# A change to a kernel

A Trainium2 kernel in Tile for eight cores. Each change is traced through the code before it is run; then its result is given, and at the end why.

## The inputs

From the reference program:

~~~python
D_MODEL = 1024
BATCH = 1
SEQ = 1024
DEPTH = 2
HEAD_DIM = 128
HEADS_PER_GROUP = 4
ATT_PATTERNS = ((128, 1), (512, 4), (2048, 16))
N_GROUPS = 3
N_ATT_HEADS = N_GROUPS * HEADS_PER_GROUP
ATT_QKV_WIDTH = N_ATT_HEADS * HEAD_DIM
ATT_OUT_WIDTH = HEADS_PER_GROUP * HEAD_DIM
ATT_BLOCK = 64
NEG_INF = -1e30
LRU_WIDTH = D_MODEL
LRU_BLOCKS = 4
LRU_BLOCK_WIDTH = LRU_WIDTH // LRU_BLOCKS
CONV_WIDTH = 4
CONV_LEFT = 2
RG_C = 8.0
NORM_EPS = 1e-6
IN_WIDTH = 3 * ATT_QKV_WIDTH + ATT_OUT_WIDTH + 2 * LRU_WIDTH + 2 * D_MODEL
kernel_name = "hybrid_dilated_attn_rglru_encoder"
_drawn_inputs = setup_float32
def setup_float32(seed: int = 0) -> dict:
    key = jax.random.key(0)
    ks = jax.random.split(key, 16)
    f32 = jnp.float32
    nrm = lambda k, shp, scale: jax.random.normal(k, shp, f32) * scale
    a_init = jax.random.uniform(ks[11], (DEPTH, 2, LRU_WIDTH), f32, 0.9, 0.999)
    p0 = a_init ** (1.0 / RG_C)
    return {
        "x": nrm(ks[0], (BATCH, SEQ, D_MODEL), 1.0),
        "norm_g": 1.0 + nrm(ks[1], (DEPTH, D_MODEL), 0.1),
        "w_in": nrm(ks[2], (DEPTH, D_MODEL, IN_WIDTH), D_MODEL ** -0.5),
        "b_gate": nrm(ks[3], (DEPTH, 2 * D_MODEL), 0.1),
        "conv_w": nrm(ks[4], (DEPTH, CONV_WIDTH, LRU_WIDTH), CONV_WIDTH ** -0.5),
        "conv_b": nrm(ks[5], (DEPTH, LRU_WIDTH), 0.05),
        "rg_w_a": nrm(ks[6], (DEPTH, 2, LRU_BLOCKS, LRU_BLOCK_WIDTH, LRU_BLOCK_WIDTH), LRU_BLOCK_WIDTH ** -0.5),
        "rg_b_a": nrm(ks[7], (DEPTH, 2, LRU_WIDTH), 0.1),
        "rg_w_x": nrm(ks[8], (DEPTH, 2, LRU_BLOCKS, LRU_BLOCK_WIDTH, LRU_BLOCK_WIDTH), LRU_BLOCK_WIDTH ** -0.5),
        "rg_b_x": nrm(ks[9], (DEPTH, 2, LRU_WIDTH), 0.1),
        "rg_lam": jnp.log(p0) - jnp.log1p(-p0),
        "w_o_att": nrm(ks[12], (DEPTH, ATT_OUT_WIDTH, D_MODEL), ATT_OUT_WIDTH ** -0.5),
        "w_o_lru": nrm(ks[13], (DEPTH, LRU_WIDTH, D_MODEL), LRU_WIDTH ** -0.5),
        "w_out": nrm(ks[14], (DEPTH, D_MODEL, D_MODEL), D_MODEL ** -0.5),
        "final_g": 1.0 + nrm(ks[15], (D_MODEL,), 0.1),
    }
def setup_float32(seed=0):
    import zlib
    import numpy as np
    out = dict(_drawn_inputs(seed))
    spreads = {}
    factors = {'rg_b_a': 5.793, 'rg_b_x': 3.164}
    for name, (base, spread) in spreads.items():
        noise = np.random.default_rng([zlib.crc32(name.encode()), seed]).standard_normal(out[name].shape)
        drawn = base * np.exp(spread * noise) if base else spread * noise
        out[name] = __import__('jax').numpy.asarray(drawn.astype(out[name].dtype))
    for name, factor in factors.items():
        out[name] = (out[name] * factor).astype(out[name].dtype)
    return out
def setup_inputs():
    return {k: jnp.asarray(v).astype(jnp.bfloat16) for k, v in setup_float32(0).items()}
~~~

## The kernel

This version passes the check below. Parts that the changes do not touch are left out, as marked.

~~~python
import numpy as np
import ml_dtypes
import concourse.bass as bass
from concourse import mybir
from concourse.libnrt import PhysicalAddress, get_dma_mask_from_physical, logical_to_physical_core_id
AF = mybir.ActivationFunctionType
ALU = mybir.AluOpType
BF = mybir.dt.bfloat16
F32 = mybir.dt.float32
GROUPS = [list(range(8))]
S = 1024
D = 1024
MASKED = 1e30
PIECES = ((0,), (1,), (2, 3), (4, 5), (6, 7))
WHERE = {k: (i, j) for i, ks in enumerate(PIECES) for j, k in enumerate(ks)}
CQ, CK, CV, CGA, CXL, CGL, CGT = 0, 1536, 3072, 4608, 5120, 6144, 7168
def input_shard_spec():
    return {"x": (None, ("core_a", "core_b", "hbm"), None)}
def _dist_tables():
    out = np.full((2, 128, 2048), MASKED, np.float32)
    i = np.arange(128)[:, None]
    for p in range(2):
        t = out[p]
        band = lambda d, u: np.where(np.abs(d) <= 64, u * np.abs(d), MASKED)
        for r in range(2):
            j = np.arange(256)[None, :]
            jq = 2 * i + r
            t[:, 512 * r : 512 * r + 256] = band(2 * (j - jq), 1)
            t[:, 512 * r + 256 : 512 * r + 512] = band(2 * (j - jq) + 1 - 2 * p, 1)
            for s in range(2):
                jh = (256 if s == 0 else -32) + np.arange(32)[None, :]
                o = 1024 + 64 * (2 * s + r)
                t[:, o : o + 32] = band(2 * (jh - jq), 1)
                t[:, o + 32 : o + 64] = band(2 * (jh - jq) + 1 - 2 * p, 1)
        for s in range(2):
            ik = (128 if s == 0 else -64) + np.arange(64)[None, :]
            t[:, 1280 + 64 * s : 1344 + 64 * s] = band(ik - i, 4)
            d2 = np.abs(np.arange(256)[None, :] - 128 * s - i)
            t[:, 1536 + 256 * s : 1792 + 256 * s] = np.where(d2 % 4 == 0, 4 * d2, MASKED)
        t[:, 1408:1536] = band(np.arange(128)[None, :] - i, 4)
    return out.astype(ml_dtypes.bfloat16)
def _slope_table():
    out = np.zeros((8, 128, 4), np.float32)
    for c in range(8):
        for g in range(3):
            out[c, :, g] = -(2.0 ** (-8.0 * (g * 4 + c // 2 + 1) / 12.0))
    return out
def kernel(tc, ins, outs):
    nc = tc.nc
    with (
        tc.sbuf_pool(name="const", bufs=1) as cp,
        tc.sbuf_pool(name="wts", bufs=1) as wp,
        tc.sbuf_pool(name="act", bufs=1) as ap,
        tc.psum_pool(name="ps", bufs=1) as pp,
    ):
        _body(tc, nc, ins, outs, cp, wp, ap, pp)
def _body(tc, nc, ins, outs, cp, wp, ap, pp):
    V, A, G, T, SP = nc.vector, nc.scalar, nc.gpsimd, nc.tensor, nc.sync
# ... lines 59 to 62 left out
    def edge(later, earlier, sync=False):
        kind = mybir.DependencyClass.Sync if sync else mybir.DependencyClass.NoSync
        tc.add_manual_dep(later.ins, earlier.ins.name, mybir.DependencyInfo(kind, mybir.DependencyReason.DATA), reason="order")
    def order(*seq):
        for a, b in zip(seq, seq[1:]):
            edge(b, a)
    def pj(shape=(128, 512), dt=F32):
        return pp.tile(list(shape), dt, name="pj", tag="pj", bufs=4)
    xT = cp.tile([128, 8, 128], BF, name="xT")
    x1 = cp.tile([128, 8, 128], BF, name="x1")
    xb = ap.tile([128, 1024], BF, name="xb", tag="P", bufs=2)
    A.dma_start(out=xb[:], in_=ins["x"][0, :, :])
    ident = cp.tile([128, 128], BF, name="ident")
    A.dma_start(out=ident[:], in_=ident_d[:, :])
    prow = cp.tile([128, 128], BF, name="prow")
# ... lines 78 to 93 left out
    def load(**kw):
        ld = SP.dma_start(**kw)
        if late[0] is not None:
            edge(ld, late[0], sync=True)
        if depth[0] and len(chain) >= depth[0]:
            edge(ld, chain[-depth[0]], sync=True)
        chain.append(ld)
    r0 = 0
    rows = {}
    def load_rows(key, src, n, eng=None):
        nonlocal r0
        if eng is None:
            load(out=prow[r0 : r0 + n, :], in_=src)
        else:
            eng.dma_start(out=prow[r0 : r0 + n, :], in_=src)
        rows[key] = r0
        r0 += n
    load_rows("ng", ins["norm_g"][:, :].rearrange("l (k p) -> (l k) p", p=128), 16, A)
    prm = cp.tile([128, 128], F32, name="prm")
    W = [dict(), dict()]
    def ldw(l, key, col, bufs=2):
        t = wp.tile([128, 8, 128], BF, name="w_" + key, tag="w_" + key, bufs=1)
        load(out=t[:], in_=w_in[l, :, col].rearrange("(k p) f -> p k f", p=128))
        W[l][key] = t
    def load_first(l):
        ldw(l, "xo", bass.ds(own + CXL, 128))
        ldw(l, "gl", bass.ds(own + CGL, 128))
        if l == 0:
            load_rows("cwo", ins["conv_w"][:, :, bass.ds(own, 128)].rearrange("l j c -> (l j) c"), 8)
            load_rows("cbo", ins["conv_b"][:, bass.ds(own, 128)], 2)
            load_rows("ba", ins["rg_b_a"][:, :, bass.ds(own, 128)].rearrange("l j c -> (l j) c"), 4)
            load_rows("bx", ins["rg_b_x"][:, :, bass.ds(own, 128)].rearrange("l j c -> (l j) c"), 4)
            load_rows("lam", ins["rg_lam"][:, :, bass.ds(own, 128)].rearrange("l j c -> (l j) c"), 4)
            load_rows("bgo", ins["b_gate"][:, bass.ds(own, 128)], 2)
            load_rows("bgl", ins["b_gate"][:, bass.ds(own + 1024, 128)], 2)
    def load_local(l):
        ldw(l, "k0", bass.ds(hoff + CK, 128))
        ldw(l, "v0", bass.ds(hoff + CV, 128))
    def load_mid(l):
        ldw(l, "q0", bass.ds(hoff + CQ, 128))
        ldw(l, "ga", bass.ds(hoff + CGA, 128))
        lw = wp.tile([128, 2, 2, 2, 128], BF, name="w_lru", tag="w_lru", bufs=1)
        for m, key in enumerate(("rg_w_a", "rg_w_x")):
            for hf, ro in enumerate((ownc, othc)):
                load(
                    out=lw[:, m, :, hf, :],
                    in_=ins[key][l, :, :, :, bass.ds(ownc, 128)]
                    .rearrange("d n p c -> (n p) d c")[bass.ds(blk + ro, 128), :, :],
                )
        W[l]["lru"] = lw
    def load_more(l):
        ldw(l, "k1", bass.ds(hoff + (CK + 512), 128))
        ldw(l, "q1", bass.ds(hoff + (CQ + 512), 128))
        ldw(l, "k2", bass.ds(hoff + (CK + 1024), 128))
    def load_rest(l):
        ldw(l, "q2", bass.ds(hoff + (CQ + 1024), 128))
        t = wp.tile([128, 8, 256], BF, name="w_v12", tag="w_v12", bufs=1)
        for g in range(2):
            load(
                out=t[:, :, g * 128 : g * 128 + 128],
                in_=w_in[l, :, bass.ds(hoff + (CV + 512 + 512 * g), 128)].rearrange("(k p) f -> p k f", p=128),
            )
        W[l]["v12"] = t
        ldw(l, "gt0", bass.ds(own + CGT, 128))
        ldw(l, "gt1", bass.ds(own + (CGT + 1024), 128))
    def load_big(l):
        for key, nm, n in (("ol", "w_o_lru", 8), ("oa", "w_o_att", 4), ("out", "w_out", 8)):
            t = wp.tile([128, n, 1024], BF, name="w_" + key, tag="w_" + key, bufs=1)
            for c in range(n // 2):
                load(out=t[:, 2 * c : 2 * c + 2, :],
                     in_=ins[nm][l, c * 256 : c * 256 + 256, :].rearrange("(k p) f -> p k f", p=128))
            W[l][key] = t
    load_first(0)
    bias = cp.tile([128, 4, 1024], F32, name="bias")
    dist = ap.tile([128, 2048], BF, name="dist", tag="z", bufs=2)
    slope = cp.tile([128, 4], F32, name="slope")
    def tables(s_, act):
        done = []
        def put(s_, r_, c0, n, o, g):
            dst, src = bias[:, 2 * s_ + r_, c0 : c0 + n], dist[:, o : o + n]
            if act:
                done.append(A.activation(out=dst, in_=src, func=AF.Copy, scale=slope[:, g : g + 1]))
            else:
                done.append(G.tensor_scalar(out=dst, in0=src, scalar1=slope[:, g : g + 1], scalar2=1.0, op0=ALU.mult, op1=ALU.mult))
        for r_ in range(2):
            put(s_, r_, 0, 512, 512 * r_, 0)
            put(s_, r_, 512, 64, 1024 + 64 * (2 * s_ + r_), 0)
            put(s_, r_, 576, 64, 1280 + 64 * s_, 1)
            put(s_, r_, 640, 128, 1408, 1)
            put(s_, r_, 768, 256, 1536 + 256 * s_, 2)
        return done
    hident = cp.tile([128, 128], BF, name="hident")
    halve = V.tensor_scalar(out=hident[:], in0=ident[:], scalar1=0.5, scalar2=None, op0=ALU.mult)
    dident = cp.tile([128, 128], BF, name="dident")
    psel = cp.tile([128, 32], F32, name="psel")
    pick = [V.tensor_tensor(out=psel[:], in0=ident[:, 0:32], in1=ident[:, 32:64], op=ALU.add)]
    for c in (2, 3):
        pick.append(V.tensor_tensor(out=psel[:], in0=psel[:], in1=ident[:, 32 * c : 32 * c + 32], op=ALU.add))
    double = V.tensor_scalar(out=dident[:], in0=ident[:], scalar1=2.0, scalar2=None, op0=ALU.mult)
    cst = cp.tile([128, 4], F32, name="cst")
# ... lines 194 to 197 left out
    ones = cp.tile([128, 128], BF, name="ones")
    V.memset(ones[:], 1.0)
    idle = ap.tile([128, 512], BF, name="idle", tag="xl", bufs=1)
    V.memset(idle[:], 0.0)
    warm = pp.tile([128, 512], F32, name="warm", tag="sc", bufs=2)
    for _ in range(5):
        T.matmul(warm[:], lhsT=idle[:, 0:128], rhs=idle[:], start=True, stop=True)
    ng = cp.tile([128, 16], F32, name="ng")
    pst = pj((128, 128), BF)
    T.transpose(pst[:, 0:16], prow[0:16, :], ident[0:16, 0:16])
    V.tensor_copy(out=ng[:], in_=pst[:, 0:16])
    A.preload_act_table_set("natural_log_exp_and_others")
    snts = []
    def send_piece(l, pc, src):
        ks = PIECES[pc]
        n = len(ks)
        xo = ap.tile([128, n, 128], BF, name="xo%d" % pc, tag="xo%d" % pc, bufs=1)
        snt = V.tensor_tensor(out=xo[:], in0=src,
                        in1=ng[:, 8 * l + ks[0] : 8 * l + ks[0] + n].unsqueeze(2).to_broadcast([128, n, 128]), op=ALU.mult)
        snts.append(snt)
        if l == 0 and pc == 0:
            for pid_ in pids:
                edge(snt, pid_)
        return xo
    def rstd_row(sq, behind=None):
        ps = pp.tile([128, 128], F32, name="rs", tag="sc", bufs=2)
        for k in range(8):
            mm = T.matmul(ps[:], lhsT=ones[:], rhs=sq[:, k, :], start=(k == 0), stop=(k == 7))
            if k == 0 and behind is not None:
                edge(mm, behind)
        rsb = ap.tile([128, 128], F32, name="rsb", tag="rsb", bufs=1)
        A.activation(out=rsb[:], in_=ps[:], func=AF.Ln, bias=cst[:, 2:3])
        A.activation(out=rsb[:], in_=rsb[:], func=AF.Exp, scale=-0.5)
        return rsb
    def gather(snd, sq, first):
        NP = len(PIECES)
        ev = [ap.tile([128, 8, len(ks), 128], BF, name="ev%d" % pc, tag="ev%d" % pc, bufs=1) for pc, ks in enumerate(PIECES)]
        evr = ap.tile([128, 8, 128], F32, name="evr", tag="gs", bufs=1)
        with tc.collective(replica_groups=GROUPS, shared_outs=[e[:] for e in ev] + [evr[:]], sems=NP + 1) as cc:
            def piece(pc):
                return cc.remote_dma_broadcast_einops(ev[pc][:], snd[pc][:], remote_sem=cc.sems[pc], repeat="R p k t -> S p R k t")
# ... lines 239 to 247 left out
        return ev, evr, trig
    def pair_send(src, dst):
        with tc.collective(replica_groups=GROUPS, shared_outs=[dst[:]], sems=1, alternate_barrier_sems=True) as cc:
            n = 0
            for arm in tc.SwitchCoreId([mybir.EngineType.Pool], n=128):
                peer = arm.logical ^ 1
                pa = PhysicalAddress.from_phys(logical_to_physical_core_id(peer, arm.node_id_4, trn_type="TRN2"))
                mask = get_dma_mask_from_physical(arm.pa.phys, pa.phys)
                n = bin(mask).count("1")
                cc.remote_dma(dst[:], src[:], remote_sem=cc.sems[0], pid=pa.pnc, routing_id=pa.rid, dma_engine_mask=mask)
            cc.wait_inc(cc.sems[0], n, acquire=[dst[:]])
    def a2a(src, dst, pat="R p S f -> S p R f"):
        with tc.collective(replica_groups=GROUPS, shared_outs=[dst[:]], sems=1) as cc:
            inc = cc.remote_dma_broadcast_einops(dst[:], src[:], remote_sem=cc.sems[0], rearrange=pat)
            cc.wait_inc(cc.sems[0], inc, acquire=[dst[:]])
            return cc.last_trigger
    def params(behind):
        pst = pp.tile([128, 128], BF, name="pst", tag="sc", bufs=2)
        edge(T.transpose(pst[:], prow[:], ident[:]), behind)
        first = V.tensor_copy(out=prm[:], in_=pst[:])
        hb = cp.tile([128, 128], F32, name="hb")
        rest = [V.tensor_scalar(out=hb[:], in0=prm[:], scalar1=0.5, scalar2=None, op0=ALU.mult)]
        lam = rows["lam"]
        sp4 = cp.tile([128, 8], F32, name="sp4")
        A.activation(out=sp4[:, 0:4], in_=prm[:, lam : lam + 4], func=AF.Abs)
        A.activation(out=sp4[:, 0:4], in_=sp4[:, 0:4], func=AF.Exp, scale=-1.0)
        A.activation(out=sp4[:, 0:4], in_=sp4[:, 0:4], func=AF.Ln, bias=1.0)
        rest.append(V.tensor_scalar(out=sp4[:, 4:8], in0=prm[:, lam : lam + 4], scalar1=-1.0, scalar2=0.0, op0=ALU.mult, op1=ALU.max))
        rest.append(V.tensor_add(out=sp4[:, 0:4], in0=sp4[:, 0:4], in1=sp4[:, 4:8]))
        rest.append(V.tensor_scalar(out=sp4[:, 0:4], in0=sp4[:, 0:4], scalar1=-4.0, scalar2=None, op0=ALU.mult))
        return hb, sp4, first, rest
    fg = cp.tile([128, 256], BF, name="fg")
    hb = sp4 = None
    pids = []
    for eng, par in ((V, vpar), (G, gpar)):
        scr = cp.tile([128, 2], F32, name="scr%d" % len(pids))
# ... lines 284 to 286 left out
    sq0 = ap.tile([128, 8, 128], BF, name="sq0", tag="junk", bufs=1)
    for pc, ks in enumerate(PIECES):
        n = len(ks)
        pt = pj((128, n, 128), BF)
# ... lines 291 to 299 left out
        A.activation(out=sq0[:, ks[0] : ks[0] + n, :], in_=pt[:], func=AF.Square, scale=1.0 / 32.0)
        A.copy(out=xT[:, ks[0] : ks[0] + n, :], in_=pt[:])
    for _ in range(4):
        wm = T.matmul(warm[:], lhsT=idle[:, 0:128], rhs=idle[:], start=True, stop=True)
        edge(wm, tp)
    for l in range(2):
        w = W[l]
        ps4 = [pj() for _ in range(4)]
        def piece_in(ev, steps):
            for pc, key in steps:
                for nh in range(2):
                    for k in PIECES[pc]:
                        mm = T.matmul(ps4[nh if key == "xo" else 2 + nh][:], lhsT=w[key][:, k, :],
                                      rhs=ev[pc][:, 4 * nh : 4 * nh + 4, WHERE[k][1], :], start=(k == 0), stop=(k == 7))
            return mm
# ... lines 315 to 327 left out
        def full_k(wt, nh, k, ps):
            return T.matmul(ps[:], lhsT=wt[:, k, :], rhs=ev[WHERE[k][0]][:, 4 * nh : 4 * nh + 4, WHERE[k][1], :], start=(k == 0), stop=(k == 7))
        def full(wt, nh, ps):
            for k in range(8):
                full_k(wt, nh, k, ps)
# ... lines 333 to 339 left out
        mm = piece_in(ev, ((0, "gl"), (1, "xo"), (1, "gl"), (2, "xo"), (3, "xo"), (2, "gl")))
# ... lines 341 to 343 left out
        xp = [ap.tile([128, len(ks), 512], BF, name="xp%d" % pc, tag="xp%d" % pc, bufs=1) for pc, ks in enumerate(PIECES)]
# ... lines 345 to 354 left out
        gr = ap.tile([128, 1024], BF, name="gr", tag="h0", bufs=1)
        for nh in range(2):
            rawg.append(A.copy(out=gr[:, 512 * nh : 512 * nh + 512], in_=ps4[2 + nh][:]))
            grs = G.tensor_tensor(out=gr[:, 512 * nh : 512 * nh + 512], in0=gr[:, 512 * nh : 512 * nh + 512], in1=rsf[:, 512 * nh : 512 * nh + 512], op=ALU.mult)
        def half(wt, ps, behind=None):
            for k in range(8):
                mm = T.matmul(ps[:], lhsT=wt[:, k, :], rhs=xp[WHERE[k][0]][:, WHERE[k][1], :], start=(k == 0), stop=(k == 7))
                if k == 0 and behind is not None:
                    edge(mm, behind)
            return mm
        xl = ap.tile([128, 1028], BF, name="xl", tag="xl", bufs=1)
# ... lines 366 to 370 left out
        xc = ap.tile([128, 1024], BF, name="xc", tag="xc", bufs=1)
        xco = ap.tile([128, 1024], BF, name="xco", tag="xco", bufs=1)
        cw = rows["cwo"] + 4 * l
        cb = rows["cbo"] + l
        acc = ap.tile([128, 1024], F32, name="cacc", tag="cacc", bufs=1)
# ... lines 376 to 386 left out
        sg = ap.tile([128, 1024], BF, name="sg", tag="sg", bufs=1)
        for nh in range(2):
            th = ap.tile([128, 512], BF, name="th", tag="th", bufs=2)
# ... lines 390 to 392 left out
        qT = ap.tile([128, 3, 2, 256], BF, name="qT", tag="qT", bufs=1)
        kv = ap.tile([128, 1024], BF, name="kv", tag="kv", bufs=1)
        kvo = ap.tile([128, 1024], BF, name="kvo", tag="kvo", bufs=1)
        kp = ap.tile([128, 2, 2, 256], BF, name="kp", tag="kp", bufs=1)
        v12 = ap.tile([128, 2, 2, 256], BF, name="v12", tag="v12", bufs=1)
        vc = ap.tile([128, 2, 2, 128], BF, name="vc", tag="vc", bufs=1)
        ps = pj()
        half(w["k0"], ps)
        rawk = A.copy(out=kv[:, 0:512], in_=ps[:])
        ps = pj((128, 4, 128))
# ... lines 403 to 407 left out
        if l == 0:
            order(rawk, *tables(0, True))
# ... lines 410 to 418 left out
        if l == 0:
            order(scale, *tables(1, False))
        q0mm = []
        def qproj(g):
            ps = pj()
            mm = half(w["q%d" % g], ps, v0mm)
            if g == 0:
                q0mm.append(mm)
            if g == 2:
                return A.activation(out=qT[:, g].rearrange("d r i -> d i r"), in_=ps[:].rearrange("d (i r) -> d i r", r=2),
                                    func=AF.Copy, scale=128.0 ** -0.5)
            return V.tensor_scalar(out=qT[:, g].rearrange("d r i -> d i r"), in0=ps[:].rearrange("d (i r) -> d i r", r=2),
                            scalar1=128.0 ** -0.5, scalar2=None, op0=ALU.mult)
        def kproj(g):
            ps = pj()
            half(w["k%d" % g], ps)
            return V.tensor_copy(out=kp[:, g - 1].rearrange("d r i -> d i r"), in_=ps[:].rearrange("d (i r) -> d i r", r=2))
        evq0 = qproj(0)
        tanhs = []
        sa = ap.tile([128, 2, 256], BF, name="sa", tag="sa", bufs=1)
        ps = pj()
        half(w["ga"], ps, q0mm[0])
        th = ap.tile([128, 512], BF, name="th", tag="th", bufs=2)
        tanhs.append(A.activation(out=th[:], in_=ps[:], func=AF.Tanh, scale=0.5))
        for scale in scales:
            edge(scale, tanhs[0])
        asilu = V.scalar_tensor_tensor(out=sa[:].rearrange("d r i -> d i r"), in0=th[:].rearrange("d (i r) -> d i r", r=2), scalar=1.0,
                               in1=ps[:].rearrange("d (i r) -> d i r", r=2), op0=ALU.add, op1=ALU.mult)
        hs = []
        tr = {}
        for m in range(2):
            for d in range(2):
                t = ap.tile([128, 1024], BF if m else F32, name="t%d%d" % (m, d), tag="t%d%d" % (m, d), bufs=1)
# ... lines 452 to 467 left out
        evv = []
        for r in range(2):
            ps = pj((128, 2, 256))
            for c in range(2):
                for k in range(8):
                    vmm = T.matmul(ps[:, c, :], lhsT=xp[WHERE[k][0]][:, WHERE[k][1], 256 * c + r : 256 * c + r + 255 : 2], rhs=w["v12"][:, k, :],
                             start=(k == 0), stop=(k == 7))
            evv.append(A.copy(out=v12[:, r], in_=ps[:]))
# ... lines 476 to 484 left out
        for d in range(2):
            a, ix = tr[0, d], tr[1, d]
            sq = ap.tile([128, 1024], F32, name="sq", tag=("cacc", "z")[d], bufs=1 + d)
            sqs.append(V.scalar_tensor_tensor(out=sq[:], in0=a[:], scalar=1.0 - 2.0 ** -24, in1=a[:], op0=ALU.min, op1=ALU.mult))
            logs.append(A.activation(out=sq[:], in_=sq[:], func=AF.Ln, scale=-1.0, bias=1.0))
            mu = ap.tile([128, 1024], BF, name="mu", tag="mu", bufs=2)
# ... lines 491 to 494 left out
            h = ap.tile([128, 1024], BF, name="h%d" % d, tag="h%d" % d, bufs=1)
# ... lines 496 to 499 left out
        yl = ap.tile([128, 8, 128], BF, name="yl", tag="yl", bufs=1)
        gated = V.tensor_tensor(out=yl[:].rearrange("p a b -> p (a b)"), in0=hs[0][:], in1=sg[:], op=ALU.mult)
# ... lines 502 to 507 left out
        rl = ap.tile([128, 8, 128], BF, name="rl", tag="rl", bufs=1)
        a2a(yl, rl)
        for s in range(2):
            hr, hc = (0, 2) if s == 0 else (96, 1)
            for r in range(2):
                vc1 = V.tensor_copy(out=vc[0:32, s, r, :], in_=kv[hr : hr + 32, 512 + 128 * hc : 640 + 128 * hc])
                G.tensor_copy(out=vc[32:64, s, r, :], in_=kvo[hr : hr + 32, 512 + 128 * hc : 640 + 128 * hc])
                edge(vc1, gated)
                h1 = 0 if s == 0 else 64
                vc2 = V.tensor_copy(out=vc[64:128, s, r, :], in_=v12[h1 : h1 + 64, r, 1 - s, 0:128])
                edge(vc2, gated)
        ya = ap.tile([128, 8, 64], BF, name="ya", tag="ya", bufs=1)
        def scores(s, r):
            q = lambda g: qT[:, g, r, 128 * s : 128 * s + 128]
            sc = pp.tile([128, 1024], F32, name="sc", tag="sc", bufs=2)
            lo = 256 if s == 0 else 224
            l1 = 128 if s == 0 else 64
            for o, src in enumerate((kv, kvo)):
                smm = T.matmul(sc[:, 256 * o : 256 * o + 256], lhsT=q(0), rhs=src[:, 256 * s : 256 * s + 256], start=True, stop=True)
                edge(smm, vmm)
                T.matmul(sc[:, 512 + 32 * o : 544 + 32 * o], lhsT=q(0), rhs=src[:, lo : lo + 32], start=True, stop=True)
            T.matmul(sc[:, 576:640], lhsT=q(1), rhs=kp[:, 0, r, l1 : l1 + 64], start=True, stop=True)
            T.matmul(sc[:, 640:768], lhsT=q(1), rhs=kp[:, 0, r, 128 * s : 128 * s + 128], start=True, stop=True)
            T.matmul(sc[:, 768:1024], lhsT=q(2), rhs=kp[:, 1, r, :], start=True, stop=True)
            z = ap.tile([128, 1024], F32, name="z", tag=("z", "z", "t00", "t01")[2 * s + r], bufs=(2, 2, 1, 1)[2 * s + r])
            st = ap.tile([128, 4], F32, name="st", tag="st", bufs=4)
            ttr = V.tensor_tensor_reduce(out=z[:], in0=sc[:], in1=bias[:, 2 * s + r, :], scale=-1.0, scalar=3e38,
                                   op0=ALU.add, op1=ALU.min, accum_out=st[:, 0:1])
            edge(ttr, gated)
            P = ap.tile([128, 1024], BF, name="P", tag=("P", "mu")[s], bufs=2)
            A.activation(out=P[:], in_=z[:], func=AF.Exp, scale=-1.0, bias=st[:, 0:1], accum_out=st[:, 1:2])
            V.reciprocal(out=st[:, 2:3], in_=st[:, 1:2])
            dg = ap.tile([128, 128], BF, name="dg", tag="dg", bufs=4)
            V.tensor_scalar(out=dg[:], in0=hident[:], scalar1=st[:, 2:3], scalar2=None, op0=ALU.mult)
            return P, dg
        def mix(s, r, P, dg):
            PT = ap.tile([128, 8, 128], BF, name="PT", tag="PT", bufs=2)
            for hh in range(2):
                pt = pj((128, 4, 128))
                for c in range(4):
                    cc_ = 4 * hh + c
                    T.matmul(pt[:, c, :], lhsT=P[:, cc_ * 128 : cc_ * 128 + 128], rhs=dg[:], start=True, stop=True)
                if hh == 0:
                    last = A.copy(out=PT[:, 0:4, :], in_=pt[:])
                else:
                    V.tensor_copy(out=PT[:, 4:8, :], in_=pt[:])
            return PT, last
        def mixv(s, r, PT):
            chunks = [src[:, 512 + 256 * s + 128 * c : 640 + 256 * s + 128 * c] for src in (kv, kvo) for c in range(2)] + [
                vc[:, s, r, :], v12[:, r, s, 0:128], v12[:, r, 0, 128:256], v12[:, r, 1, 128:256]]
            po = pj((128, 128))
            for c in range(8):
                T.matmul(po[:], lhsT=chunks[c], rhs=PT[:, c, :], start=(c == 0), stop=(c == 7))
            V.tensor_tensor(out=ya[:, 4 * s : 4 * s + 4, r::2],
                            in0=po[:].rearrange("d (a b) -> d a b", a=4),
                            in1=sa[:, r, 128 * s : 128 * s + 128].rearrange("d (a b) -> d a b", a=4), op=ALU.mult)
        gsm = ap.tile([128, 8, 2, 128], BF, name="gs", tag="gs", bufs=1)
        tg = ap.tile([128, 8, 2, 128], BF, name="tg", tag="tg", bufs=1)
        def gate(m, nh):
            brow = rows["bgo" if m == 0 else "bgl"] + l
            ps = pj()
            full(w["gt%d" % m], nh, ps)
            act = A.activation(out=gsm[:, 4 * nh : 4 * nh + 4, m, :], in_=ps[:].rearrange("p (r t) -> p r t", r=4), func=AF.Tanh,
                               scale=0.5, bias=hb[:, brow : brow + 1])
            for lg in logs:
                edge(act, lg)
            return act
        ml = ap.tile([128, 8, 128], F32, name="ml", tag="cacc", bufs=1)
        lps = {}
        def lru_out(*fs):
            for ff in fs:
                f4, f = ff // 4, ff % 4
                if f == 0:
                    lps[f4] = pj((128, 4, 128))
                for c in range(8):
                    T.matmul(lps[f4][:, f, :], lhsT=w["ol"][:, c, ff * 128 : ff * 128 + 128], rhs=rl[:, c, :], start=(c == 0), stop=(c == 7))
                if f == 3:
                    V.scalar_tensor_tensor(out=ml[:, 4 * f4 : 4 * f4 + 4, :], in0=tg[:, 4 * f4 : 4 * f4 + 4, 1, :], scalar=1.0,
                                           in1=lps[f4][:], op0=ALU.add, op1=ALU.mult)
        t0 = scores(0, 0)
        t1 = scores(0, 1)
        gate(1, 0)
        gate(1, 1)
        t2 = scores(1, 0)
        gate(0, 0)
        p0 = mix(0, 0, *t0)
        t3 = scores(1, 1)
        p1 = mix(0, 1, *t1)
        last = gate(0, 1)
        edge(A.preload_act_table_set("natural_log_exp_and_others"), last)
        ra = ap.tile([128, 8, 64], BF, name="ra", tag="ra", bufs=1)
        with tc.collective(replica_groups=GROUPS, shared_outs=[tg[:], ra[:]], sems=2) as cc:
            inc = cc.remote_dma_broadcast_einops(tg[:], gsm[:], remote_sem=cc.sems[0], rearrange="R p S m f -> S p R m f")
            cc.wait_inc(cc.sems[0], inc, acquire=[tg[:]])
            mixv(0, 0, p0[0])
            mixv(0, 1, p1[0])
            p2 = mix(1, 0, *t2)
            lru_out(0)
            p3 = mix(1, 1, *t3)
            lru_out(1)
            mixv(1, 0, p2[0])
            mixv(1, 1, p3[0])
# ... lines 610 to 613 left out
        if l == 1:
            for h in range(4):
                fin = ap.tile([128, 7, 256], BF, name="fin%d" % h, tag=("z", "ev2", "ev3", "ev4")[h], bufs=(2, 1, 1, 1)[h])
                fill = G.memset(fin[:], 0.0) if h % 2 else A.copy(out=fin[:].rearrange("p r f -> p (r f)"), in_=bias[:].rearrange("p a f -> p (a f)")[:, 0:1792])
# ... lines 618 to 624 left out
        mg = ap.tile([128, 8, 128], BF, name="mg", tag="k0", bufs=1)
        for f2 in range(4):
            ps = pj((128, 2, 128)) if f2 == 2 else pp.tile([128, 2, 128], F32, name="oa", tag="sc", bufs=2)
# ... lines 628 to 632 left out
            ma = ap.tile([128, 2, 128], F32, name="ma", tag="ma", bufs=3)
            V.scalar_tensor_tensor(out=ma[:], in0=tg[:, fa : fa + 2, 0, :], scalar=1.0, in1=ps[:], op0=ALU.add, op1=ALU.mult)
            (V if f2 > 1 else G).tensor_tensor(out=mg[:, fa : fa + 2, :], in0=ma[:], in1=ml[:, fa : fa + 2, :], op=ALU.add)
        if l == 0:
            pf = [pj((128, len(ks), 128)) for ks in PIECES[:4]] + [pp.tile([128, 2, 128], F32, name="pf", tag="sc", bufs=2)]
            snd = []
            sq0 = ap.tile([128, 8, 128], BF, name="sq0", tag="junk", bufs=1)
# ... lines 640 to 645 left out
            for pc, ks in enumerate(PIECES):
                n, kk = len(ks), slice(ks[0], ks[0] + len(ks))
                xw = ap.tile([128, n, 128], F32, name="xw", tag="ma", bufs=3)
# ... lines 649 to 654 left out
        else:
            pso = [pj((128, 256)) for _ in range(4)]
            psq = pp.tile([128, 4], F32, name="psq", tag="sc", bufs=2)
            ssq = ap.tile([128, 4], F32, name="ssq", tag="ssq")
            junk = ap.tile([128, 4, 256], BF, name="junk", tag="junk", bufs=1)
            rs = ap.tile([128, 4], F32, name="rso", tag="rso")
            yo = ap.tile([128, 4, 256], BF, name="yo", tag="kv", bufs=1)
            yg = ap.tile([128, 4, 256], F32, name="yg", tag="cacc", bufs=1)
            def norm(q):
                for c in range(4):
                    T.matmul(psq[32 * c : 32 * c + 32, q : q + 1], lhsT=psel[:], rhs=ssq[:, q : q + 1], start=True, stop=True)
                A.activation(out=rs[:, q : q + 1], in_=psq[:, q : q + 1], func=AF.Ln, bias=cst[:, 2:3])
                A.activation(out=rs[:, q : q + 1], in_=rs[:, q : q + 1], func=AF.Exp, scale=-0.5, bias=cst[:, 3:4])
                V.tensor_scalar(out=yo[:, q, :], in0=yg[:, q, :], scalar1=rs[:, q : q + 1], scalar2=None, op0=ALU.mult)
# ... lines 669 to 711 left out
~~~

## The check

Each version is built for the chip and then run in the instruction-level simulator with its race detector on. The run must end, and the outputs must be finite and agree with the reference within bounds. A version can fail by a data race, a semaphore race, a deadlock, NaN or inf, wrong values, a read of memory that it has not written, or a refusal by the build. The simulator fills memory that was never written with NaN and refuses most reads of bytes that still belong to an earlier tile. Tile gives a tile its slot at its first write; tiles of one tag take their slots in the order in which the code first writes them, while other ready work may be reordered; a deadlock over slots is found when the kernel is built. The race detector takes semaphore waits and drains, with what follows from them, as order. Queue order serves between TensorE's matmuls and transposes, except in the row-tile case below; on another engine it does not order a compute instruction's write after an earlier compute instruction's read, whatever the distance. It also counts as data races, when nothing orders them, two engines on one PSUM bank and 32-partition quadrant, reads included; two matmuls from different row tiles of one tiling mode into one bank and quadrant; and two Pool instructions in which different Q7 cores both read or both write the same 16 partitions, the cores being counted from each operand's start partition. A wait on an engine's compute instruction covers its earlier compute instructions. Most reads of SBUF or PSUM bytes last written under another tensor's name are refused, padding included.

## Change 1, to the kernel above

~~~diff
--- before.py
+++ after.py
@@ -13,31 +13,31 @@
 MASKED = 1e30
 PIECES = ((0,), (1,), (2, 3), (4, 5), (6, 7))
 WHERE = {k: (i, j) for i, ks in enumerate(PIECES) for j, k in enumerate(ks)}
+HALO = (128, 96, 224, 192)
 CQ, CK, CV, CGA, CXL, CGL, CGT = 0, 1536, 3072, 4608, 5120, 6144, 7168
 def input_shard_spec():
     return {"x": (None, ("core_a", "core_b", "hbm"), None)}
 def _dist_tables():
-    out = np.full((2, 128, 2048), MASKED, np.float32)
-    i = np.arange(128)[:, None]
+    out = np.full((2, 128, 1664), MASKED, np.float32)
+    m = np.arange(128)[:, None]
+    n = m % 32
+    jo = 4 * n + m // 32
+    c = np.arange(128)[None, :]
+    band = lambda d, u: np.where(np.abs(d) <= 64, u * np.abs(d), MASKED)
     for p in range(2):
-        t = out[p]
-        band = lambda d, u: np.where(np.abs(d) <= 64, u * np.abs(d), MASKED)
-        for r in range(2):
-            j = np.arange(256)[None, :]
-            jq = 2 * i + r
-            t[:, 512 * r : 512 * r + 256] = band(2 * (j - jq), 1)
-            t[:, 512 * r + 256 : 512 * r + 512] = band(2 * (j - jq) + 1 - 2 * p, 1)
-            for s in range(2):
-                jh = (256 if s == 0 else -32) + np.arange(32)[None, :]
-                o = 1024 + 64 * (2 * s + r)
-                t[:, o : o + 32] = band(2 * (jh - jq), 1)
-                t[:, o + 32 : o + 64] = band(2 * (jh - jq) + 1 - 2 * p, 1)
-        for s in range(2):
-            ik = (128 if s == 0 else -64) + np.arange(64)[None, :]
-            t[:, 1280 + 64 * s : 1344 + 64 * s] = band(ik - i, 4)
-            d2 = np.abs(np.arange(256)[None, :] - 128 * s - i)
-            t[:, 1536 + 256 * s : 1792 + 256 * s] = np.where(d2 % 4 == 0, 4 * d2, MASKED)
-        t[:, 1408:1536] = band(np.arange(128)[None, :] - i, 4)
+        o = out[p]
+        o[:, 0:128] = band(2 * (c - jo), 1)
+        o[:, 128:256] = band(2 * (c - jo) + 1 - 2 * p, 1)
+        for t in range(4):
+            jq = 128 * t + jo
+            h = HALO[t] + np.concatenate([np.arange(32), 160 + np.arange(32)])[None, :]
+            o[:, 256 + 128 * t : 320 + 128 * t] = band(2 * (h - jq), 1)
+            o[:, 320 + 128 * t : 384 + 128 * t] = band(2 * (h - jq) + 1 - 2 * p, 1)
+            dn = np.abs(c - 32 * t - n)
+            o[:, 1024 + 128 * t : 1152 + 128 * t] = np.where(dn % 2 == 0, 8 * dn, MASKED)
+        for t in range(2):
+            o[:, 768 + 128 * t : 896 + 128 * t] = band(c - 64 * t - jo // 2, 4)
+            o[:, 1536 + 64 * t : 1600 + 64 * t] = band((128, 64)[t] + c[:, 0:64] - 64 * (t + 1) - jo // 2, 4)
     return out.astype(ml_dtypes.bfloat16)
 def _slope_table():
     out = np.zeros((8, 128, 4), np.float32)
@@ -164,23 +164,24 @@
                      in_=ins[nm][l, c * 256 : c * 256 + 256, :].rearrange("(k p) f -> p k f", p=128))
             W[l][key] = t
     load_first(0)
-    bias = cp.tile([128, 4, 1024], F32, name="bias")
-    dist = ap.tile([128, 2048], BF, name="dist", tag="z", bufs=2)
+    bias = cp.tile([128, 4, 704], F32, name="bias")
+    dist = ap.tile([128, 1664], BF, name="dist", tag="z", bufs=2)
     slope = cp.tile([128, 4], F32, name="slope")
-    def tables(s_, act):
+    def tables(ts, act):
         done = []
-        def put(s_, r_, c0, n, o, g):
-            dst, src = bias[:, 2 * s_ + r_, c0 : c0 + n], dist[:, o : o + n]
+        def put(t, c0, n, o, g):
+            dst, src = bias[:, t, c0 : c0 + n], dist[:, o : o + n]
             if act:
                 done.append(A.activation(out=dst, in_=src, func=AF.Copy, scale=slope[:, g : g + 1]))
             else:
                 done.append(G.tensor_scalar(out=dst, in0=src, scalar1=slope[:, g : g + 1], scalar2=1.0, op0=ALU.mult, op1=ALU.mult))
-        for r_ in range(2):
-            put(s_, r_, 0, 512, 512 * r_, 0)
-            put(s_, r_, 512, 64, 1024 + 64 * (2 * s_ + r_), 0)
-            put(s_, r_, 576, 64, 1280 + 64 * s_, 1)
-            put(s_, r_, 640, 128, 1408, 1)
-            put(s_, r_, 768, 256, 1536 + 256 * s_, 2)
+        for t in ts:
+            put(t, 0, 256, 0, 0)
+            put(t, 256, 128, 256 + 128 * t, 0)
+            put(t, 384, 128, 768 + 128 * (t % 2), 1)
+            put(t, 512, 128, 1024 + 128 * t, 2)
+            if t in (1, 2):
+                put(t, 640, 64, 1472 + 64 * t, 1)
         return done
     hident = cp.tile([128, 128], BF, name="hident")
     halve = V.tensor_scalar(out=hident[:], in0=ident[:], scalar1=0.5, scalar2=None, op0=ALU.mult)
@@ -197,6 +198,10 @@
     V.memset(cst[:, 3:4], float(np.log(0.5)))
     ones = cp.tile([128, 128], BF, name="ones")
     V.memset(ones[:], 1.0)
+    vc = cp.tile([128, 4, 128], BF, name="vc")
+    G.memset(vc[:], 0.0)
+    vh = cp.tile([128, 2, 2, 128], BF, name="vh")
+    G.memset(vh[:], 0.0)
     idle = ap.tile([128, 512], BF, name="idle", tag="xl", bufs=1)
     V.memset(idle[:], 0.0)
     warm = pp.tile([128, 512], F32, name="warm", tag="sc", bufs=2)
@@ -390,12 +395,13 @@
             A.activation(out=th[:], in_=gr[:, 512 * nh : 512 * nh + 512], func=AF.Tanh, scale=0.5)
             silu = V.scalar_tensor_tensor(out=sg[:, 512 * nh : 512 * nh + 512], in0=th[:], scalar=1.0, in1=gr[:, 512 * nh : 512 * nh + 512], op0=ALU.add, op1=ALU.mult)
             order(conv, silu)
-        qT = ap.tile([128, 3, 2, 256], BF, name="qT", tag="qT", bufs=1)
+        qT = ap.tile([128, 3, 4, 4, 32], BF, name="qT", tag="qT", bufs=1)
         kv = ap.tile([128, 1024], BF, name="kv", tag="kv", bufs=1)
         kvo = ap.tile([128, 1024], BF, name="kvo", tag="kvo", bufs=1)
-        kp = ap.tile([128, 2, 2, 256], BF, name="kp", tag="kp", bufs=1)
-        v12 = ap.tile([128, 2, 2, 256], BF, name="v12", tag="v12", bufs=1)
-        vc = ap.tile([128, 2, 2, 128], BF, name="vc", tag="vc", bufs=1)
+        kp1 = ap.tile([128, 2, 256], BF, name="kp1", tag="kp1", bufs=1)
+        kp2 = ap.tile([128, 4, 128], BF, name="kp2", tag="kp2", bufs=1)
+        v1 = ap.tile([128, 2, 2, 128], BF, name="v1", tag="v1", bufs=1)
+        v2 = ap.tile([128, 4, 128], BF, name="v2", tag="v2", bufs=1)
         ps = pj()
         half(w["k0"], ps)
         rawk = A.copy(out=kv[:, 0:512], in_=ps[:])
@@ -406,7 +412,7 @@
         evv0 = A.copy(out=kv[:, 512:1024].rearrange("p (c d) -> p c d", c=4), in_=ps[:])
         pair_send(kv, kvo)
         if l == 0:
-            order(rawk, *tables(0, True))
+            order(rawk, *tables((0, 1), True))
         scales = []
         for pc, ks in enumerate(PIECES):
             for j in range(len(ks)):
@@ -417,33 +423,34 @@
                 if pc > 2:
                     scales.append(scale)
         if l == 0:
-            order(scale, *tables(1, False))
+            order(scale, *tables((2, 3), False))
         q0mm = []
+        perm = lambda a: a.rearrange("d (n u) -> d u n", u=4)
         def qproj(g):
             ps = pj()
             mm = half(w["q%d" % g], ps, v0mm)
             if g == 0:
                 q0mm.append(mm)
             if g == 2:
-                return A.activation(out=qT[:, g].rearrange("d r i -> d i r"), in_=ps[:].rearrange("d (i r) -> d i r", r=2),
-                                    func=AF.Copy, scale=128.0 ** -0.5)
-            return V.tensor_scalar(out=qT[:, g].rearrange("d r i -> d i r"), in0=ps[:].rearrange("d (i r) -> d i r", r=2),
+                return A.activation(out=qT[:, g], in_=ps[:].rearrange("d (t n u) -> d t u n", t=4, u=4), func=AF.Copy, scale=128.0 ** -0.5)
+            return V.tensor_scalar(out=qT[:, g], in0=ps[:].rearrange("d (t n u) -> d t u n", t=4, u=4),
                             scalar1=128.0 ** -0.5, scalar2=None, op0=ALU.mult)
         def kproj(g):
             ps = pj()
             half(w["k%d" % g], ps)
-            return V.tensor_copy(out=kp[:, g - 1].rearrange("d r i -> d i r"), in_=ps[:].rearrange("d (i r) -> d i r", r=2))
+            if g == 2:
+                return V.tensor_copy(out=kp2[:], in_=perm(ps[:]))
+            return V.tensor_copy(out=kp1[:].rearrange("d r i -> d i r"), in_=ps[:].rearrange("d (i r) -> d i r", r=2))
         evq0 = qproj(0)
         tanhs = []
-        sa = ap.tile([128, 2, 256], BF, name="sa", tag="sa", bufs=1)
+        sa = ap.tile([128, 512], BF, name="sa", tag="sa", bufs=1)
         ps = pj()
         half(w["ga"], ps, q0mm[0])
         th = ap.tile([128, 512], BF, name="th", tag="th", bufs=2)
         tanhs.append(A.activation(out=th[:], in_=ps[:], func=AF.Tanh, scale=0.5))
         for scale in scales:
             edge(scale, tanhs[0])
-        asilu = V.scalar_tensor_tensor(out=sa[:].rearrange("d r i -> d i r"), in0=th[:].rearrange("d (i r) -> d i r", r=2), scalar=1.0,
-                               in1=ps[:].rearrange("d (i r) -> d i r", r=2), op0=ALU.add, op1=ALU.mult)
+        asilu = V.scalar_tensor_tensor(out=sa[:], in0=th[:], scalar=1.0, in1=ps[:], op0=ALU.add, op1=ALU.mult)
         hs = []
         tr = {}
         for m in range(2):
@@ -466,13 +473,14 @@
         evk2 = kproj(2)
         evq2 = qproj(2)
         evv = []
-        for r in range(2):
-            ps = pj((128, 2, 256))
-            for c in range(2):
+        for g in range(2):
+            ps = pj((128, 4, 128))
+            for c in range(4):
+                first_, step = ((256 * (c % 2) + c // 2, 2) if g == 0 else (c, 4))
                 for k in range(8):
-                    vmm = T.matmul(ps[:, c, :], lhsT=xp[WHERE[k][0]][:, WHERE[k][1], 256 * c + r : 256 * c + r + 255 : 2], rhs=w["v12"][:, k, :],
-                             start=(k == 0), stop=(k == 7))
-            evv.append(A.copy(out=v12[:, r], in_=ps[:]))
+                    vmm = T.matmul(ps[:, c, :], lhsT=xp[WHERE[k][0]][:, WHERE[k][1], first_ : first_ + 127 * step + 1 : step],
+                                   rhs=w["v12"][:, k, 128 * g : 128 * g + 128], start=(k == 0), stop=(k == 7))
+            evv.append(A.copy(out=(v2[:] if g else v1[:].rearrange("p r c d -> p (r c) d")), in_=ps[:]))
         pre = A.preload_act_table_set("natural_log_exp_and_others")
         for t_ in tanhs:
             edge(pre, t_)
@@ -507,60 +515,77 @@
         order(pre, exs[0], exs[1], logs[0], mus[0], logs[1], mus[1], evq2, evv[0], evv[1])
         rl = ap.tile([128, 8, 128], BF, name="rl", tag="rl", bufs=1)
         a2a(yl, rl)
-        for s in range(2):
-            hr, hc = (0, 2) if s == 0 else (96, 1)
+        for base, src, eng in ((0, kv, V), (64, kvo, G)):
+            srcv = src[:, 512:1024].rearrange("p (c d) -> p c d", c=4)
+            for dst, o in ((vc[base : base + 32, 1:3, :], srcv[96:128, 0:2, :]), (vc[base + 32 : base + 64, 1:3, :], srcv[0:32, 2:4, :]),
+                           (vc[base : base + 32, 0, :], srcv[0:32, 1, :]), (vc[base + 32 : base + 64, 3, :], srcv[96:128, 2, :])):
+                cp_ = eng.tensor_copy(out=dst, in_=o)
+                if eng is V:
+                    edge(cp_, gated)
+        edge(V.tensor_copy(out=vh[64:128, 0], in_=v1[0:64, :, 1, :]), gated)
+        edge(V.tensor_copy(out=vh[64:128, 1], in_=v1[64:128, :, 0, :]), gated)
+        ya = ap.tile([128, 8, 64], BF, name="ya", tag="ya", bufs=1)
+        def scores(*ts):
+            scs = [pp.tile([128, 1024], F32, name="sc", tag="sc", bufs=2) for _ in ts]
+            for t, sc in zip(ts, scs):
+                q0 = qT[:, 0, t].rearrange("d u n -> d (u n)")
+                for o, src in enumerate((kv, kvo)):
+                    smm = T.matmul(sc[:, 128 * o : 128 * o + 128], lhsT=q0, rhs=src[:, 128 * t : 128 * t + 128], start=True, stop=True)
+                    edge(smm, vmm)
+                    smm = T.matmul(sc[:, 256 + 64 * o : 320 + 64 * o], lhsT=q0,
+                             rhs=src[:, HALO[t] : HALO[t] + 320].rearrange("d (a b) -> d a b", a=2)[:, :, 0:32], start=True, stop=True)
+            for t, sc in zip(ts, scs):
+                def tiled(c0, n, g, keys):
+                    for u in range(4):
+                        mm = T.matmul(sc[32 * u : 32 * u + 32, c0 : c0 + n], lhsT=qT[:, g, t, u, :], rhs=keys(u), start=True, stop=True)
+                        edge(mm, smm)
+                tiled(384, 128, 1, lambda u: kp1[:, u % 2, 128 * (t // 2) : 128 * (t // 2) + 128])
+                tiled(512, 128, 2, lambda u: kp2[:, u, :])
+                if t in (1, 2):
+                    tiled(640, 64, 1, lambda u: kp1[:, u % 2, 192 - 64 * t : 256 - 64 * t])
+            out = []
+            for t, sc in zip(ts, scs):
+                n = 704 if t in (1, 2) else 640
+                z = ap.tile([128, 704], F32, name="z", tag=("z", "z", "t00", "t01")[t], bufs=(2, 2, 1, 1)[t])
+                st = ap.tile([128, 4], F32, name="st", tag="st", bufs=4)
+                ttr = V.tensor_tensor_reduce(out=z[:, 0:n], in0=sc[:, 0:n], in1=bias[:, t, 0:n], scale=-1.0, scalar=3e38,
+                                             op0=ALU.add, op1=ALU.min, accum_out=st[:, 0:1])
+                edge(ttr, gated)
+                P = ap.tile([128, 704], BF, name="P", tag=("P", "P", "mu", "mu")[t], bufs=2)
+                A.activation(out=P[:, 0:n], in_=z[:, 0:n], func=AF.Exp, scale=-1.0, bias=st[:, 0:1], accum_out=st[:, 1:2])
+                V.reciprocal(out=st[:, 2:3], in_=st[:, 1:2])
+                dg = ap.tile([128, 128], BF, name="dg", tag="dg", bufs=4)
+                V.tensor_scalar(out=dg[:], in0=hident[:], scalar1=st[:, 2:3], scalar2=None, op0=ALU.mult)
+                out.append((t, P, dg))
+            return out
+        def mix(t, P, dg):
+            PT = ap.tile([128, 6, 128], BF, name="PT", tag="PT", bufs=2)
+            for cs in ((0, 1, 2), (3, 4, 5)):
+                if t in (0, 3):
+                    cs = [c for c in cs if c < 5]
+                pt = pj((128, len(cs), 128))
+                for i, c in enumerate(cs):
+                    c0 = min(128 * c, 576)
+                    T.matmul(pt[:, i, :], lhsT=P[:, c0 : c0 + 128], rhs=dg[:], start=True, stop=True)
+                if cs[0] == 0:
+                    A.copy(out=PT[:, 0:3, :], in_=pt[:])
+                else:
+                    V.tensor_copy(out=PT[:, 3 : 3 + len(cs), :], in_=pt[:])
+            return t, PT
+        def mixv(t, PT):
+            po = pj((128, 128))
+            T.matmul(po[:], lhsT=kv[:, 512 + 128 * t : 640 + 128 * t], rhs=PT[:, 0, :], start=True, stop=False)
+            T.matmul(po[:], lhsT=kvo[:, 512 + 128 * t : 640 + 128 * t], rhs=PT[:, 1, :], start=False, stop=False)
+            cls = lambda a: a.rearrange("d (b r n) -> d r b n", b=2, r=2)
             for r in range(2):
-                vc1 = V.tensor_copy(out=vc[0:32, s, r, :], in_=kv[hr : hr + 32, 512 + 128 * hc : 640 + 128 * hc])
-                G.tensor_copy(out=vc[32:64, s, r, :], in_=kvo[hr : hr + 32, 512 + 128 * hc : 640 + 128 * hc])
-                edge(vc1, gated)
-                h1 = 0 if s == 0 else 64
-                vc2 = V.tensor_copy(out=vc[64:128, s, r, :], in_=v12[h1 : h1 + 64, r, 1 - s, 0:128])
-                edge(vc2, gated)
-        ya = ap.tile([128, 8, 64], BF, name="ya", tag="ya", bufs=1)
-        def scores(s, r):
-            q = lambda g: qT[:, g, r, 128 * s : 128 * s + 128]
-            sc = pp.tile([128, 1024], F32, name="sc", tag="sc", bufs=2)
-            lo = 256 if s == 0 else 224
-            l1 = 128 if s == 0 else 64
-            for o, src in enumerate((kv, kvo)):
-                smm = T.matmul(sc[:, 256 * o : 256 * o + 256], lhsT=q(0), rhs=src[:, 256 * s : 256 * s + 256], start=True, stop=True)
-                edge(smm, vmm)
-                T.matmul(sc[:, 512 + 32 * o : 544 + 32 * o], lhsT=q(0), rhs=src[:, lo : lo + 32], start=True, stop=True)
-            T.matmul(sc[:, 576:640], lhsT=q(1), rhs=kp[:, 0, r, l1 : l1 + 64], start=True, stop=True)
-            T.matmul(sc[:, 640:768], lhsT=q(1), rhs=kp[:, 0, r, 128 * s : 128 * s + 128], start=True, stop=True)
-            T.matmul(sc[:, 768:1024], lhsT=q(2), rhs=kp[:, 1, r, :], start=True, stop=True)
-            z = ap.tile([128, 1024], F32, name="z", tag=("z", "z", "t00", "t01")[2 * s + r], bufs=(2, 2, 1, 1)[2 * s + r])
-            st = ap.tile([128, 4], F32, name="st", tag="st", bufs=4)
-            ttr = V.tensor_tensor_reduce(out=z[:], in0=sc[:], in1=bias[:, 2 * s + r, :], scale=-1.0, scalar=3e38,
-                                   op0=ALU.add, op1=ALU.min, accum_out=st[:, 0:1])
-            edge(ttr, gated)
-            P = ap.tile([128, 1024], BF, name="P", tag=("P", "mu")[s], bufs=2)
-            A.activation(out=P[:], in_=z[:], func=AF.Exp, scale=-1.0, bias=st[:, 0:1], accum_out=st[:, 1:2])
-            V.reciprocal(out=st[:, 2:3], in_=st[:, 1:2])
-            dg = ap.tile([128, 128], BF, name="dg", tag="dg", bufs=4)
-            V.tensor_scalar(out=dg[:], in0=hident[:], scalar1=st[:, 2:3], scalar2=None, op0=ALU.mult)
-            return P, dg
-        def mix(s, r, P, dg):
-            PT = ap.tile([128, 8, 128], BF, name="PT", tag="PT", bufs=2)
-            for hh in range(2):
-                pt = pj((128, 4, 128))
-                for c in range(4):
-                    cc_ = 4 * hh + c
-                    T.matmul(pt[:, c, :], lhsT=P[:, cc_ * 128 : cc_ * 128 + 128], rhs=dg[:], start=True, stop=True)
-                if hh == 0:
-                    last = A.copy(out=PT[:, 0:4, :], in_=pt[:])
-                else:
-                    V.tensor_copy(out=PT[:, 4:8, :], in_=pt[:])
-            return PT, last
-        def mixv(s, r, PT):
-            chunks = [src[:, 512 + 256 * s + 128 * c : 640 + 256 * s + 128 * c] for src in (kv, kvo) for c in range(2)] + [
-                vc[:, s, r, :], v12[:, r, s, 0:128], v12[:, r, 0, 128:256], v12[:, r, 1, 128:256]]
-            po = pj((128, 128))
-            for c in range(8):
-                T.matmul(po[:], lhsT=chunks[c], rhs=PT[:, c, :], start=(c == 0), stop=(c == 7))
-            V.tensor_tensor(out=ya[:, 4 * s : 4 * s + 4, r::2],
-                            in0=po[:].rearrange("d (a b) -> d a b", a=4),
-                            in1=sa[:, r, 128 * s : 128 * s + 128].rearrange("d (a b) -> d a b", a=4), op=ALU.mult)
+                T.matmul(cls(po[:])[:, r], lhsT=v1[:, r, t // 2, :], rhs=cls(PT[:, 3, :])[:, r], start=False, stop=False)
+                if t in (1, 2):
+                    T.matmul(cls(po[:])[:, r], lhsT=vh[:, t - 1, r, :], rhs=cls(PT[:, 5, :])[:, r], start=False, stop=False)
+            for u in range(4):
+                T.matmul(po[:, 32 * u : 32 * u + 32], lhsT=v2[:, u, :], rhs=PT[:, 4, 32 * u : 32 * u + 32], start=False, stop=False)
+            T.matmul(po[:], lhsT=vc[:, t, :], rhs=PT[:, 2, :], start=False, stop=True)
+            V.tensor_tensor(out=perm(ya[:].rearrange("d s j -> d (s j)")[:, 128 * t : 128 * t + 128]), in0=po[:].rearrange("d (u n) -> d u n", u=4),
+                            in1=perm(sa[:, 128 * t : 128 * t + 128]), op=ALU.mult)
         gsm = ap.tile([128, 8, 2, 128], BF, name="gs", tag="gs", bufs=1)
         tg = ap.tile([128, 8, 2, 128], BF, name="tg", tag="tg", bufs=1)
         def gate(m, nh):
@@ -584,29 +609,27 @@
                 if f == 3:
                     V.scalar_tensor_tensor(out=ml[:, 4 * f4 : 4 * f4 + 4, :], in0=tg[:, 4 * f4 : 4 * f4 + 4, 1, :], scalar=1.0,
                                            in1=lps[f4][:], op0=ALU.add, op1=ALU.mult)
-        t0 = scores(0, 0)
-        t1 = scores(0, 1)
+        t0, t1 = scores(0, 1)
         gate(1, 0)
         gate(1, 1)
-        t2 = scores(1, 0)
+        t2, t3 = scores(2, 3)
         gate(0, 0)
-        p0 = mix(0, 0, *t0)
-        t3 = scores(1, 1)
-        p1 = mix(0, 1, *t1)
+        p0 = mix(*t0)
+        p1 = mix(*t1)
         last = gate(0, 1)
         edge(A.preload_act_table_set("natural_log_exp_and_others"), last)
         ra = ap.tile([128, 8, 64], BF, name="ra", tag="ra", bufs=1)
         with tc.collective(replica_groups=GROUPS, shared_outs=[tg[:], ra[:]], sems=2) as cc:
             inc = cc.remote_dma_broadcast_einops(tg[:], gsm[:], remote_sem=cc.sems[0], rearrange="R p S m f -> S p R m f")
             cc.wait_inc(cc.sems[0], inc, acquire=[tg[:]])
-            mixv(0, 0, p0[0])
-            mixv(0, 1, p1[0])
-            p2 = mix(1, 0, *t2)
+            mixv(*p0)
+            mixv(*p1)
+            p2 = mix(*t2)
             lru_out(0)
-            p3 = mix(1, 1, *t3)
+            p3 = mix(*t3)
             lru_out(1)
-            mixv(1, 0, p2[0])
-            mixv(1, 1, p3[0])
+            mixv(*p2)
+            mixv(*p3)
             inc = cc.remote_dma_broadcast_einops(ra[:], ya[:], remote_sem=cc.sems[1], rearrange="R p S f -> S p R f")
             cc.wait_inc(cc.sems[1], inc, acquire=[ra[:]])
             sent = cc.last_trigger
~~~

### Trace

1. The hunks in order:
 - `_dist_tables`: from 2048 to 1664 columns, tiled by `t` with query order `jo = 4n + u`. New tuple `HALO`.
 - `bias`: from `[128, 4, 1024]` to `[128, 4, 704]`. `tables` takes a list of tiles, and its last `put` runs only for t in (1, 2).
 - `vc` and new `vh` go into pool `const`, zeroed by Pool.
 - `qT`, `kp1`, `kp2`, `v1`, `v2`, `sa`: new layouts.
 - The projections, value matmuls and halo copies follow those layouts.
 - `scores(*ts)` makes two `sc` tiles (tag "sc", bufs 2) and uses 32-partition output tiles. `z` and `P` are 704 wide.
 - `mix`, `mixv` and the call sequence are rewritten.

2. Table offsets. Local halo blocks start at 256 + 128t, the last ending at 768. Group 1 takes 768 to 1024, group 2 takes 1024 + 128t to 1536, and the extra blocks end at 1664. `put(t, 640, 64, 1472 + 64 * t, 1)` reads 1536 for t=1 and 1600 for t=2, which match.

3. Table values. For t=2, u=1, n=0, the query is token 257, in class 1 at index 128. Group 1 keys start at 128 * (2 // 2) = 128, and `band(c - 64*0 - jo//2)` with jo=1 gives c - 0, which is right. Group 2: the old term was `4 * d2` where `d2 % 4 == 0`. With four classes d2 = 2·dn, so `8 * dn` at even dn is the same set. The values agree.

4. Halo. t=0 reads columns 128:160 and 288:320. The second is at least 161 tokens away, doubled beyond 64, so it is masked. t=3 reads 192:224 (masked) and 352:384. The highest read, t=2, is 224:256 and 384:416. The slice end 544 is only a view bound inside 1024. `vc`: t=1 needs tokens 96:128 = `srcv[96:128, 0]` and 256:288 = `srcv[0:32, 2]`; the slices 1:3 pair with 0:2 and 2:4. t=0 and t=3 each leave one 32-row block per source unwritten by copies, but the memset zeroed it, and its weights are zero.

5. Does the Pool memset of all of `vc` race with later Pool copies into 64:128? In the memset core 4 serves partitions 64:80; in the copy core 0 does. The copy reads `kvo`, which `pair_send` delivers after reading `kv`, written by ScalarE. ScalarE earlier reads `gr` after the Pool product `grs`, and a wait on that covers Pool's earlier memset. The printed chain therefore suggests order, though part of the emission is left out. Copies against each other all span 32 partitions with cores 0 and 1 counted from the start, so no two cores meet on the same 16.

6. PSUM in `scores`. `sc` is 4096 bytes, two banks; two tiles plus four `pj` banks make eight. Columns 0:512 lie in bank 0 and 512:704 in bank 1. The tiled matmuls contract over all 128 partitions and write partitions 32u to 32u+31: these are column tiles, not row tiles. Each has `start=True` and no later accumulation. The Trainium skill's PSUM page says `first_mm` clears bits, not data, so finished neighbours in the bank keep their values.

7. Can the paired allocation stall? Both tiles of scores(0, 1) are written in code order. All tiled matmuls follow the last `smm`, and the `ttr` reads follow them. scores(2, 3) needs both slots back, freed by ttr 0 and ttr 1, which need `bias`, `sc`, `gated`, `z` and `st`. `P` has two slots under "P" and two under "mu"; `dg` and `st` have four. No cycle shows.

8. `mix`. For t=0, chunks are 0 to 4, reading up to P column 640, exactly what was written. For t=1, chunk 5 starts at min(640, 576) = 576 and ends at 704. Its first 64 columns repeat group 2, but `vh` rows 0:64 are zero. Rows 64:128 hold v1 half 1 rows 0:64 for t=1 (keys 128:192), and half 0 rows 64:128 for t=2 (keys 64:128). These match.

9. `mixv`. The first matmul writes all 128 columns of `po` with `start=True`; the rest add. The strided class columns r = u % 2 use b stride 64 and n stride 1, on output and right operand alike. `v2[:, u]` pairs with columns 32u. The evacuation maps (u, n) back to 4n + u. The accumulation is sound. `v1` indices: c=1 gives first 256 step 2, r=0, half 1, matching the `(r c)` view.

10. Who writes each `bias` byte? For each t, `put` covers 0:256, 256:384, 384:512 and 512:640. Columns 640:704 are written only under `if t in (1, 2)`. For t=0 and t=3 those 64 fp32 columns have no writer. Within `scores` this is harmless, since `n = 640` there and the read is `bias[:, t, 0:n]`.

11. Is there another reader of `bias`? An unchanged line in layer 1 reads it: `A.copy(out=fin[:].rearrange("p r f -> p (r f)"), in_=bias[:].rearrange("p a f -> p (a f)")[:, 0:1792])`, for h = 0 and h = 2. The flat length is 4·704 = 2816, so 1792 stays in bounds. Its ranges are t=0 at 0:704, t=1 at 704:1408, and t=2 columns 0:384 at 1408:1792. The last two are written. The first includes flat 640:704, the hole of step 10.

12. Did the earlier layout have that hole? There each of the four planes had `put` ranges 0:512, 512:576, 576:640, 640:768 and 768:1024, so flat 0:1792 was fully written. The new condition opens it. `bias` is its own tile in a bufs=1 pool, and the printed writers are only the `put` calls. No memset of `bias` is printed, and none is in the changed lines. The copy is in straight-line code under `l == 1`, so it runs on every core and schedule. It reads 64 columns × 4 bytes = 256 never-written bytes on each partition, which the simulator holds as NaN. Whether `fin` is later overwritten is in omitted lines and does not undo the read.

13. Remaining places. Space falls: `bias` loses 5120 bytes per partition, while `vc` and `vh` hold 1024 each. `dist` at 3328 bytes fits the "z" slot of 4096. Operands are legal: Pool never touches PSUM in the changed lines, and the four-dimensional `qT` evacuation has three free dimensions. The load of `dist` is not printed, so its width there is not judged.

14. Weighing: the layout arithmetic, banks and slots close. The Pool memset order is a possible race only, while the read of `bias` flat 640:704 is certain. Its immediate symptom could be reported as NaN in `fin`, but the fault met first is a read of bytes nobody wrote. The forecast is failure by that read, in layer 1 at the fill of `fin0`.

Verdict before the run: it reads memory that it has not written, or goes out of bounds (chance of passing: 5 in 100).

### Result

The version read memory that it had not written, or went out of bounds.

~~~text
concourse.bass_interp.WorkerFailure: Worker process crashed during simulation: 2 (exit code 1), 7 (exit code 1), 8 (exit code 1)
Worker 2 raised RuntimeError: Attempt to read data for sbuf tensor bias_133 (id: 14) accessed memory that's partially uninitialized
(The other workers' errors are in this exception's `raised`, and on stderr.)
~~~

## Trying a fix

Steps 10 to 12 found this: bias_133 is `bias`, and the partially uninitialized bytes are its flat columns 640:704, read by the `fin` fill. The fill must read 1792 written columns; 704:2496 avoids both holes without a new writer. No other printed read crosses a hole.

~~~diff
--- before.py
+++ after.py
@@ -638,5 +638,5 @@
             for h in range(4):
                 fin = ap.tile([128, 7, 256], BF, name="fin%d" % h, tag=("z", "ev2", "ev3", "ev4")[h], bufs=(2, 1, 1, 1)[h])
-                fill = G.memset(fin[:], 0.0) if h % 2 else A.copy(out=fin[:].rearrange("p r f -> p (r f)"), in_=bias[:].rearrange("p a f -> p (a f)")[:, 0:1792])
+                fill = G.memset(fin[:], 0.0) if h % 2 else A.copy(out=fin[:].rearrange("p r f -> p (r f)"), in_=bias[:].rearrange("p a f -> p (a f)")[:, 704:2496])
                 edge(fill, sent)
                 fins.append(fin)
~~~

Flat 704:2496 is tile 1 and tile 2 in full plus columns 0:384 of tile 3, all covered by `put`; its values are finite. Count and space stay the same. The copy now also depends on Pool's table writes of layer 0, which Tile orders. The crash may have hidden a race, such as the Pool writes of `vc`, or wrong values, but the arithmetic and the order traced look sound. Chance of passing: 86 in 100.

The patched version passed the check.

The run confirms that the widths, offsets and values of the change hold once the fill reads flat 704:2496; the patched version was not run on a chip. The patch cures the fault and gives up nothing of the change. The forecast's "now also depends on Pool's table writes" is false: the failing fill already read plane 2, columns 0:384, which Pool writes. Zeroing columns 640:704 of plane 0, the only hole that the fill at 0:1792 reads, would be another way to mend it; it was not run.

## Why change 1 failed

The rule that decides the case is the check's: a version can fail by a read of memory that it has not written. In the kernel before the change each plane's `put` ranges covered 0:1024, which protected the unchanged fill of `fin`.

On a chip the copy would take leftover bytes into `fin`; whether they reach an output depends on omitted lines, so harm there is unclear.

The trace in hindsight. The forecast was right, and steps 10 to 12 decided it: the conditional `put`, the flat read 0:1792, and the old full coverage. Step 5, on Pool order, rested partly on left-out lines; the patched version passed with those copies unchanged, so the simulator raised no race there. The same pass supports the layout arithmetic, banks and slots of steps 2 to 9.

To carry over. When a change shrinks a table or makes part of its fill conditional, list every remaining reader of that tile, including unchanged ones that flatten it for another purpose, and check each range against the new writers.
